# A change to a kernel

A Trainium2 kernel in raw Bass. Each change is traced through the code before it is run; then its result is given, and at the end why.

## The inputs

From the reference program:

~~~python
D_MODEL = 1024
BATCH = 1
SEQ = 512
DEPTH = 4
N_MIXERS = 3
N_FOX_LAYERS = (DEPTH + 2) // 3
N_GLA_LAYERS = (DEPTH + 1) // 3
N_GDN_LAYERS = DEPTH // 3
RMS_EPS = 1e-6
FOX_HEADS = 8
FOX_HEAD_DIM = D_MODEL // FOX_HEADS
FOX_WIDTH = FOX_HEADS * FOX_HEAD_DIM
FOX_BLOCK = 128
FOX_FGATE_BIAS = 3.0
FOX_IN_DIM = 4 * FOX_WIDTH + FOX_HEADS
GLA_HEADS = 4
GLA_KEY_DIM = D_MODEL // 2 // GLA_HEADS
GLA_VAL_DIM = D_MODEL // GLA_HEADS
GLA_WIDTH = GLA_HEADS * GLA_VAL_DIM
GLA_RANK = 16
GLA_TAU = 16.0
GLA_CHUNK = 64
GLA_IN_DIM = 2 * GLA_HEADS * GLA_KEY_DIM + 2 * GLA_WIDTH + GLA_RANK
GDN_QK_HEADS = 4
GDN_V_HEADS = 8
GDN_HEAD_DIM = D_MODEL // GDN_V_HEADS
GDN_WIDTH = GDN_V_HEADS * GDN_HEAD_DIM
GDN_CONV = 4
GDN_CHUNK = 64
GDN_CONV_DIM = 2 * GDN_QK_HEADS * GDN_HEAD_DIM + GDN_WIDTH
GDN_IN_DIM = GDN_CONV_DIM + GDN_WIDTH + 2 * GDN_V_HEADS
DEPTH_2 = 2
CHUNK = 64
Q_BLOCK = 128
N_MIXERS_2 = 2
ATTN_HEADS = 8
ATTN_HEAD_DIM = 64
ROPE_DIM = ATTN_HEAD_DIM // 4
def setup_inputs(seed=0):
    out = dict(first_inputs(seed))
    for name, value in second_inputs(seed + 1).items():
        if name != "x":
            out[name + "_2"] = value
    return out
def setup_inputs(seed=0):
    import zlib
    import numpy as np
    out = dict(_drawn_inputs(seed))
    spreads = {}
    factors = {'fox_q_gain': 8.0,
     'fox_k_gain': 8.0,
     'gla_o_gain': 3.705,
     'gdn_o_gain': 5.068,
     'attn_lambda_q1_2': 171.264,
     'attn_lambda_q2_2': 8.0,
     'attn_lambda_k2_2': 8.0,
     'attn_subln_g_2': 126.862,
     'attn_lambda_k1_2': 8.0}
    for name, (base, spread) in spreads.items():
        noise = np.random.default_rng([zlib.crc32(name.encode()), seed]).standard_normal(out[name].shape)
        drawn = base * np.exp(spread * noise) if base else spread * noise
        out[name] = jnp.asarray(drawn.astype(out[name].dtype))
    for name, factor in factors.items():
        out[name] = (out[name] * factor).astype(out[name].dtype)
    return out
~~~

## The kernel

This version passes the check below. Parts that the changes do not touch are left out, as marked.

~~~python
from contextlib import ExitStack
import concourse.bass as bass
import numpy as np
from concourse import mybir
F32 = mybir.dt.float32
F32R = mybir.dt.float32r
BF16 = mybir.dt.bfloat16
ALU = mybir.AluOpType
ACT = mybir.ActivationFunctionType
AX = mybir.AxisListType.X
P = 128
SEQ = 512
D = 1024
TT = SEQ // P
KT = D // P
COLS = 512
HALF = 4
D_FF = 2816
FT = D_FF // P
FOX_HEADS = 8
# ... lines 21 to 24 left out
ATTN_HEADS = 8
CHUNK = 64
RMS_EPS = 1e-6
LN_EPS = 1e-5
# ... lines 29 to 34 left out
DVE_STEPS = (1, 4, 7, 9, 11, 14, 17)
LAST_STEP = 17
BUILD_TURNS = 5
# ... lines 38 to 43 stand in the diff
    steps = []
    for c in range(2, 16):
        steps += [(c, 0), (c, 1)]
# ... lines 47 to 56 left out
def rotary_tables():
    half = 8
# ... lines 59 to 73 left out
def plan(layers):
    stages = []
    at = dict(pair=0, full=0, filled=0, act=0, dve=0, gated=0, small=0, loads=0, rms=0, roots=0,
              squares=0, norms=0, added=0, mixer={})
    def stage(kind, pairs=0, panels=0, full=0, filled=0, act=0, dve=0, gated=0,
              small=0, loads=0, rms=0, roots=0, squares=0, norms=0, added=0, **more):
        st = dict(kind=kind, panels=panels, n_full=full, n_act=act, n_dve=dve, **{k: at[k] for k in at if k != "mixer"})
        st.update(more)
        st["nth"] = at["mixer"].get(kind, 0)
        at["mixer"][kind] = st["nth"] + 1
        before = stages[-1] if stages else None
        st["free0"] = (st["act"], st["dve"])
        if before and before["kind"] in ("project", "ffn_up") and kind in ("project", "ffn_up", "join"):
            st["free0"] = (st["act"] - before["n_act"] // before["panels"], st["dve"] - before["n_dve"] // before["panels"])
        st["after_fill"] = [s["kind"] for s in stages if s["kind"] not in ("prep", "loads")][-1:] in (["fill"], ["join"])
        st["mixer"] = [s["kind"] for s in stages if s["kind"] not in ("prep", "loads")][-1:] in (
            [["fox"], ["gla"], ["gdn"], ["attn"]])
        earlier = [s["norm"] for s in stages if "norm" in s]
        st["source"] = "xn" if earlier[-1:] == ["rms"] else "x"
        stages.append(st)
        for key, n in (("pair", pairs), ("full", full), ("filled", filled), ("act", act), ("dve", dve),
                       ("gated", gated), ("small", small), ("loads", loads), ("rms", rms),
                       ("roots", roots), ("squares", squares), ("norms", norms), ("added", added)):
            at[key] += n
    def fill(norm, which=0):
        stage("fill", filled=8, dve=8, norm=norm, which=which, rms=int(norm == "rms"),
              roots=TT * (norm != "plain"), last=False)
    def join(weights, layer, keep, norm, which, last=False):
# ... lines 102 to 108 stand in the diff
        plain = layers[n + 1] == "attn"
        join(weights, layer, 1.0, "plain" if plain else "rms", n + 1)
    def loads(n):
        if n < len(layers) and layers[n] in PREP_LOADS:
            stage("loads", layer_kind=layers[n], layer=layers[:n].count(layers[n]), loads=PREP_LOADS[layers[n]])
    def project(weights, layer, col, panels, rows, by, to, gated=0, sides=()):
        stage("project", pairs=panels, panels=panels, full=3 * panels, weights=weights, layer=layer, col=col,
              rows=rows, by=by, to=to, sides=sides, nth_layer=0, act=4 * panels * (by == "act"), dve=4 * panels * (by == "dve"), gated=gated)
    n_fox = n_ffn = 0
    loads(0)
    for n, name in enumerate(layers):
# ... lines 120 to 134 left out
        if name == "gdn":
            stage("prep", layer_kind="gdn", layer=0, small=1)
            project("gdn_w_in", 0, 0, 4, False, "dve", "conv", sides=(None, "gdn logits", "gdn turned", "gdn sums"))
            stage("gdn", layer=0, pairs=2, full=6, gated=KT, squares=16, norms=2, roots=2)
            loads(n + 1)
            mixed(n, "gdn_w_out", 0)
        if name == "attn":
# ... lines 142 to 149 stand in the diff
            project("conv_w_in_2", 0, D, 2, False, "act", "copy A")
            project("conv_w_in_2", 0, 2 * D, 2, False, "dve", "gated conv")
            project("conv_w_in_2", 0, 0, 2, False, "dve", "gate G", gated=KT)
            join("conv_w_out_2", 0, ALPHA, "ln1", n_ffn)
# ... lines 154 to 160 left out
def six_mixer_stack(nc, t, out):
# ... lines 162 to 164 left out
    with ctx:
        base = -(-nc.sbuf_base // 64) * 64
        KB = 1024
        def sb(name, offset_kb, shape, dt=F32):
            return nc.alloc_sbuf_tensor_at(name, shape, dt, offset=base + int(offset_kb * KB))
        raw = sb("weights_raw", 0, [P, 2, HALF, COLS])
        w_hi = sb("weights_high", 16, [P, 2, HALF, COLS], F32R)
# ... lines 172 to 176 left out
        buf_b = sb("B", 112, [P, 8, SEQ])
        buf_c = sb("C", 128, [P, 8, SEQ])
        buf_d = sb("D", 144, [P, 8, SEQ])
        c_rows = buf_c[:].rearrange("p (t c) n -> p t (c n)", t=TT)
        g_hi = sb("gated_high", 160, [P, KT, SEQ], F32R)
        g_lo = sb("gated_low", 176, [P, KT, SEQ], F32R)
# ... lines 183 to 189 left out
        C0 = 200
        N_CONSTS = 8
        ident = sb("identity", C0, [P, P])
# ... lines 193 to 199 left out
        soft = sb("softmax_statistics", C0 + 2.875, [P, 32])
# ... lines 201 to 204 left out
        cols = sb("columns", C0 + 4.5, [P, 96])
        vec = sb("vectors", C0 + 4.875, [P, 64])
        logf = sb("log_forget", 118, [P, SEQ])
        logf_e = sb("log_forget_part", 120, [P, SEQ])
# ... lines 209 to 220 stand in the diff
        lam_rows = sb("lambda_vectors", C0 + 5.375, [P, 4, 64])
        lam_work = sb("lambda_work", C0 + 6.375, [P, 64])
        low_rank = sb("gate_low_rank", 160, [P, SEQ])
# ... lines 224 to 248 left out
        selector = sb("row_selector", 192, [P, 16, P])
        gated_conv = sb("gated_convolution", 198, [P, SEQ])
        q_t = sb("queries", 160, [P, FOX_HEADS, SEQ])
        k_t = sb("keys", 176, [P, FOX_HEADS, SEQ])
# ... lines 253 to 259 left out
        cum_split = sb("cumulated_high_and_low", 196, [P, SEQ], F32R)
        def norm_scratch(name, offset_kb):
# ... lines 262 to 268 stand in the diff
        bank = [ctx.enter_context(nc.psum_tensor(f"bank{n}", [P, SEQ], F32)) for n in range(8)]
        def sem(name):
# ... lines 271 to 278 left out
        dve_freed = sem("banks_freed_by_dve")
# ... lines 280 to 290 left out
        gated_raw = sem("gated_raw_done")
        gated_high = sem("gated_high_done")
        gated_low = sem("gated_low_done")
# ... lines 294 to 303 left out
        rows_r = sem("norm_rows_done")
        fox = {n: sem("fox_" + n) for n in (
            "consts", "logits", "log", "cum_rows", "cum_split", "squares", "sums", "rows", "rows_turned", "q_taken", "k_taken",
# ... lines 307 to 314 stand in the diff
            "inner_full", "inner", "out_full", "out_taken", "update", "state", "z_taken", "spread")}
        gdn = {n: sem("gdn_" + n) for n in (
            "silu", "rows", "turned", "logits", "logs", "g", "sums", "columns", "exps", "factors", "spread", "qk_ready", "keys_full",
            "keys_rows", "z_taken", "values_full", "values_rows", "selector", "norm_spread")}
# ... lines 319 to 331 left out
        def prep_loads(st):
            kind, layer = st["layer_kind"], st["layer"]
# ... lines 334 to 357 left out
        def gated_tile(st, h):
            if st["kind"] == "project":
                return gated_conv
            if st["kind"] == "fox":
                return fox_gated[:, h % 2]
            n = "gdn out" if st["kind"] == "gdn" else st["kind"]
            return scratch_at[n]["gated" if h % 2 == 0 else "gated_second"]
# ... lines 365 to 371 left out
        def wait_bank(eng, st, j, b):
            if b < 3:
                eng.wait_ge(bank_full, st["full"] + 3 * j + b + 1)
            else:
                eng.wait_ge(w_used[1], st["pair"] + j + 1)
        block = ctx.enter_context(nc.Block())
        @block.sync
        def _(sp):
            for tt in range(TT):
                sp.dma_start(x[:, tt], t["x"][0, tt * P:tt * P + P]).then_inc(x_loaded[tt], 16)
            def load_slot(pair, odd, parts):
                if not (isinstance(pair, int) and pair == 0):
                    sp.wait_ge(w_split, 8 * pair - 4 + 4 * odd)
                for dst, src in parts:
                    sp.dma_start(raw[:, odd][dst], src).then_inc(w_loaded[odd], 16)
            for st in stages:
                if st["kind"] == "project":
# ... lines 389 to 395 left out
                    panel(st["pair"], slice(st["col"], st["col"] + COLS))
                    if st["panels"] > 2:
                        with sp.Fori(1, st["panels"]) as j:
# ... lines 399 to 406 stand in the diff
                                ((slice(None), slice(2 * m, 2 * m + 2)),
                                 w[:, HALF * odd + 2 * m:HALF * odd + 2 * m + 2, col:col + COLS]) for m in range(2)])
                if st["kind"] == "ffn_up":
                    half = COLS // 2
# ... lines 411 to 434 left out
        def _(pool):
            pool.memset(ident[:], 0.0).then_inc(pool_step, 1)
# ... lines 437 to 467 left out
        def _(pe):
            pe.wait_ge(consts, N_CONSTS)
            def all_free(st):
                for s, n in ((act_freed, st["act"]), (dve_freed, st["dve"])):
                    if n:
                        pe.wait_ge(s, n)
# ... lines 474 to 619 left out
            def piece(pair, b, odd, dst, rows):
                for k in range(HALF):
                    if b == 0:
                        pe.wait_ge(w_split, 8 * pair + 4 * odd + k + 1)
                    kt = HALF * odd + k
                    if rows:
                        sides = [v[:, kt, b * P:b * P + P] for v in (xt_hi, xt_lo)], [v[:, odd, k] for v in (w_hi, w_lo)]
                    else:
                        sides = [v[:, odd, k, b * P:b * P + P] for v in (w_hi, w_lo)], [v[:, kt] for v in (xt_hi, xt_lo)]
                    ins = three(dst[:], *sides, kt == 0, kt == KT - 1)
                if b == 3:
                    ins.then_inc(w_used[odd], 1)
                elif odd:
                    ins.then_inc(bank_full, 1)
            def norm_sums(st, rows, n_rows, dst, base=0, norm=0):
                squares = scratch(st, norm)["squares"]
                for k, row in enumerate(rows):
                    pe.wait_ge(squares_done, st["squares"] + base + k + 1)
                    ins = pe.matmul(dst[0:n_rows], pick[:, 15 - row:15 - row + n_rows], squares[:, k % 2],
                                    start=k == 0, stop=k == len(rows) - 1)
                    ins.then_inc(squares_used, 1)
            def spread(st, n, counter, freed, n_rows, dst, norm=0):
                if n >= 4:
                    pe.wait_ge(gated_raw, st["gated"] + freed(n))
                pe.matmul(dst[:], selector[0:n_rows, n], scratch(st, norm)["reciprocals"][0:n_rows], start=True, stop=True).then_inc(counter, 1)
            for st in stages:
# ... lines 646 to 653 left out
                if kind == "join":
                    slots, n_slots = st["slots"], len(st["slots"])
                    hi, lo = (h_hi, h_lo) if st["up"] else (g_hi, g_lo)
                    def slot_is_split(n):
                        k0, k = slots[n]
                        if st["up"]:
                            pe.wait_ge(h_low, FT * st["layer"] + k0 + k)
                        else:
                            pe.wait_ge(gated_low, st["gated"] - KT + k0 + k)
                    def add_slot(n, b, opens=False):
# ... lines 664 to 667 left out
                        for j, m in order:
                            if opens:
                                pe.wait_ge(w_split, 8 * (st["pair"] + n // 2) + 4 * (n % 2) + 2 * m + j + 1)
                            first, last = n == 0 and m == 0, n == n_slots - 1 and m == k - 1
# ... lines 672 to 676 left out
                    for n in range(n_slots - 2):
                        slot_is_split(n)
                        order = (2, 3, 0, 1) if st["up"] and n == 0 else range(TT)
                        for m, b in enumerate(order):
                            if n == 0 and m == 0:
                                for s, v in zip((act_freed, dve_freed), st["free0"]):
                                    if v:
                                        pe.wait_ge(s, v)
# ... lines 685 to 690 stand in the diff
                                    pe.wait_ge(gated_raw, st["gated"])
                            ins = add_slot(n, b, m == 0)
                        ins.then_inc(w_used[n % 2], 1)
# ... lines 694 to 710 left out
                if kind == "fox":
                    def rows_pair(p, half):
                        at, tiles = 8 * (st["pair"] + p), (2 * half, 2 * half + 1)
                        for odd in range(2):
                            for b in tiles:
                                if not odd and p:
                                    pe.wait_ge(fox["rows"], 16 * nth + 4 * p + b - 3)
                                elif not odd:
                                    pe.wait_ge(dve_freed, st["dve"] - 6 + 2 * b)
                                    if b == 0 and st["act"]:
                                        pe.wait_ge(act_freed, st["act"])
                                for k in range(HALF):
                                    if b == 0:
                                        pe.wait_ge(w_split, at + 4 * odd + k + 1)
                                    kt = HALF * odd + k
# ... lines 726 to 754 left out
                    def scores(n):
# ... lines 756 to 758 left out
                        dst, keys = bank[2 + n % 3], (i + 1) * P
# ... lines 760 to 772 left out
                    def weigh(h):
# ... lines 774 to 780 left out
                        ins.then_inc(fox["out_full"], 1)
                    for p in range(4):
# ... lines 783 to 789 left out
                        if p == 0:
                            pe.wait_ge(dve_freed, st["dve"])
# ... lines 792 to 798 left out
                    n_all = FOX_HEADS * TT
# ... lines 800 to 804 left out
                    for n in range(n_all):
# ... lines 806 to 809 left out
                        turn(n)
                        if n % TT == 3 and n > TT:
# ... lines 812 to 825 stand in the diff
                                .then_inc(diff["scores"], 1)
# ... lines 827 to 861 stand in the diff
                            pe.wait_ge(gla["z_taken"], c - 1)
                        piece(st["pair"] + c // 4, c % 4, odd, bank[c % 2], False)
                    pe.wait_ge(dve_freed, st["dve"] - 4)
# ... lines 865 to 868 left out
                    pe.wait_ge(gla["keys"], GLA_HEADS)
# ... lines 870 to 885 left out
                    for tt in range(TT):
# ... lines 887 to 889 left out
                        if tt:
                            pe.wait_ge(gla["out_taken"], 2 * tt)
# ... lines 892 to 1096 left out
        def _(act):
            steps = [0]
            def link(ins):
                steps[0] += 1
                ins.then_inc(act_step, 1)
                act.wait_ge(act_step, steps[0])
# ... lines 1103 to 1112 left out
            def weights_high(pair, odd):
                if isinstance(pair, int) and pair >= n_pairs:
                    return
                used = [] if isinstance(pair, int) and pair == 0 else [(w_used[odd], pair)]
                wait_all(act, (w_loaded[odd], 32 * (pair + 1)), *used)
                act.activation(w_hi[:, odd], raw[:, odd], ACT.Copy).then_inc(w_high, 1)
            def high(st, h):
                if st["kind"] == "project":
                    act.wait_ge(dve_freed, st["dve"] + h + 1)
                else:
                    act.wait_ge(gated_raw, st["gated"] + h + 1)
                act.activation(g_hi[:, h], gated_tile(st, h)[:], ACT.Copy).then_inc(gated_high, 1)
            def root(st, n, ap):
                act.wait_ge(root_in, st["roots"] + n + 1)
                act.activation(ap, ap, ACT.Sqrt).then_inc(root_out, 1)
            def square_tiles(st, tiles, base=0, norm=0):
                squares = scratch(st, norm)["squares"]
                for k, src in enumerate(tiles):
                    n = st["squares"] + base + k
                    if k >= 2 or base == 2:
                        act.wait_ge(squares_used, n - 1)
                    o = squares[:, k % 2] if len(src.shape) == 2 else \
                        squares[:, k % 2].rearrange("p (t n) -> p t n", t=TT)
                    act.activation(o, src, ACT.Square).then_inc(squares_done, 1)
# ... lines 1137 to 1165 left out
            for st in stages:
# ... lines 1167 to 1252 left out
                if kind == "fox":
# ... lines 1254 to 1266 left out
                    def exponentials(n):
# ... lines 1268 to 1271 left out
                        keys = (i + 1) * P
# ... lines 1273 to 1298 left out
                    for p in range(4):
# ... lines 1300 to 1309 left out
                        if p == 0:
# ... lines 1311 to 1313 left out
                            act.activation(e, e, ACT.Ln, bias=1.0).then_inc(fox["log"], 1)
# ... lines 1315 to 1317 left out
                    n_all = FOX_HEADS * TT
# ... lines 1319 to 1333 left out
                    take_out(FOX_HEADS - 1)
                    for h in range(4, FOX_HEADS):
                        high(st, h)
# ... lines 1337 to 1342 stand in the diff
                        for c in range(2):
                            act.wait_ge(diff["max"], 2 * n + c + 1)
# ... lines 1345 to 1378 stand in the diff
                        act.activation(buf_d[:, n], bank[n % 2][:], ACT.Silu).then_inc(gla["z_taken"], 1)
                    take_gate(0)
                    take_gate(1)
                    for tt in range(TT):
                        act.wait_ge(gla["keys_turned"], tt + 1)
                        if tt == 0:
                            act.wait_ge(gla["keys"], GLA_HEADS)
                        act.activation(k_rows[:, tt], bank[4 + tt % 2][:], ACT.Copy).then_inc(gla["keys_rows"], 1)
                    for tt in range(TT):
                        for g in range(2):
                            act.wait_ge(gla["out_full"], 2 * tt + g + 1)
                            act.activation(buf_a[:, 4 * g:4 * g + 4, tt * P:tt * P + P],
                                           bank[4 + g][:].rearrange("p (n l) -> p n l", l=P), ACT.Copy)\
                                .then_inc(gla["out_taken"], 1)
# ... lines 1393 to 1398 left out
                    act.wait_ge(gla["out_taken"], 2 * TT)
# ... lines 1400 to 1411 left out
                if kind == "gdn":
# ... lines 1413 to 1441 left out
                    def take_step(tt, g, n):
# ... lines 1443 to 1446 left out
                        dst = {1: x2, 2: x3, 3: x4, 5: x1, 6: x2, 8: x3, 10: x4, 11: x1, 12: x3, 13: x4, 15: x1,
# ... lines 1448 to 1467 left out
        def _(dve):
            steps = [0]
            def link(ins):
                steps[0] += 1
                ins.then_inc(dve_step, 1)
                dve.wait_ge(dve_step, steps[0])
            def low(st, h):
                dve.wait_ge(gated_high, st["gated"] + h + 1)
                dve.tensor_tensor(g_lo[:, h], gated_tile(st, h)[:], g_hi[:, h].bitcast(F32), ALU.subtract).then_inc(gated_low, 1)
            def newton(u, y, t):
                link(dve.tensor_tensor(t, y, y, ALU.mult))
                link(dve.scalar_tensor_tensor(t, t, -0.5, u, ALU.mult, ALU.mult))
                return dve.scalar_tensor_tensor(y, t, 1.5, y, ALU.add, ALU.mult)
# ... lines 1481 to 1485 left out
            def norm_rows(st, src, n_rows, count, eps, norm=0, base=0, n_squares=16):
                dve.wait_ge(squares_used, st["squares"] + base + n_squares)
                u, y, t = [scratch(st, norm)[n][0:n_rows] for n in ("mean_squares", "reciprocals", "newton")]
                link(dve.tensor_scalar(u, src[0:n_rows], 1.0 / count, eps, ALU.mult, ALU.add))
                rsqrt(st, norm, u, t, y, t).then_inc(rows_r, 1)
            def make_selector(counter, n=16):
                dve.tensor_copy(selector[:, 0:n], ident[:, 0:n].unsqueeze(2).to_broadcast([P, n, P]))\
                    .then_inc(counter, 1)
# ... lines 1494 to 1520 left out
            def by_tile(ap):
                return ap.rearrange("p (t n) -> p t n", t=TT)
# ... lines 1523 to 1547 left out
                    dve.tensor_tensor_scan(x_, resets[:], a_, 0.0, ALU.mult, ALU.add).then_inc(gla["sums"], 1)
# ... lines 1549 to 1571 left out
            for st in stages:
                kind, nth = st["kind"], st["nth"]
                if kind in ("fill", "join"):
# ... lines 1575 to 1624 left out
                    def add(tt):
# ... lines 1626 to 1664 left out
                if kind == "project":
                    to = st["to"]
                    for j in range(st["panels"]):
                        if j < len(st.get("sides", ())) and st["sides"][j]:
                            side(st, st["sides"][j], j % 2)
                        for b in range(4 if st.get("by", "dve") == "dve" else 0):
# ... lines 1671 to 1673 left out
                            if to in ("A", "B", "C"):
                                dst = {"A": buf_a, "B": buf_b, "C": buf_c}[to]
                                o = c_rows[:, b, COLS * j:COLS * j + COLS] if st["rows"] else dst[:, n]
                                dve.tensor_copy(o, src[:]).then_inc(dve_freed, 1)
                            if to.startswith("rotary"):
                                scale = 64 ** -.5 if to[-1] == "A" else 1.0
                                dst = (buf_a if to[-1] == "A" else buf_b)[:, n]
                                dve.tensor_copy(rotary_in[:], src[:]).then_inc(dve_freed, 1)
                                dve.wait_ge(dve_freed, st["dve"] + n + 1)
                                link(dve.stream_shuffle(rotary_sin[:], rotary_in[:], SWAP))
# ... lines 1684 to 1690 stand in the diff
                                for k in range(3):
                                    s = 3 - k
                                    ins = dve.scalar_tensor_tensor(y[:, s:], src[:, :SEQ - s],
# ... lines 1694 to 1697 left out
                                ins.then_inc(dve_freed, 1)
                            if to == "gated conv":
# ... lines 1700 to 1702 left out
                                dve.tensor_tensor(buf_a[:, n], buf_a[:, n], src[:], ALU.mult).then_inc(dve_freed, 1)
                                dve.wait_ge(dve_freed, st["dve"] + n + 1)
                                taps(buf_b[:, n], buf_a[:, n], [cols[:, 8 * k + n:8 * k + n + 1] for k in range(3)])
                            if to == "gate G":
                                if n:
                                    low(st, n - 1)
                                    dve.wait_ge(gated_low, st["gated"] + n)
                                dve.tensor_tensor(gated_conv[:], buf_b[:, n], src[:], ALU.mult).then_inc(dve_freed, 1)
                    if to == "gate G":
                        low(st, KT - 1)
                if kind == "ffn_up":
                    def up(j, four, first=False):
                        for m in range(2):
                            if m == 0:
                                dve.wait_ge(bank_full, st["full"] + 3 * j + 3)
# ... lines 1718 to 1722 left out
                            dve.tensor_tensor(hidden[:, m], gate_act[:, m], bank[4 * four + 2 + m][:], ALU.mult)\
                                .then_inc(dve_freed, 1)
# ... lines 1725 to 1734 left out
                if kind == "fox":
# ... lines 1736 to 1791 left out
                        dve.tensor_scalar(p, p, s, None, ALU.mult).then_inc(fox["normed"], 1)
                    def take_values(c):
                        p, b = 4 + c // 4, c % 4
                        wait_bank(dve, st, p, b)
                        half = p // 6
                        dve.tensor_copy(c_rows[:, b, COLS * half:COLS * half + COLS], bank[c % 2][:])\
                            .then_inc(fox["v_taken"], 1)
                    def gate(h):
                        dve.wait_ge(fox["silu"], 2 * nth + 1 + h // 4)
                        dve.wait_ge(fox["out_taken"], 8 * nth + h + 1)
                        if h >= 2:
                            dve.wait_ge(gated_low, st["gated"] + h - 1)
                        dve.tensor_tensor(fox_gated[:, h % 2], buf_d[:, h], q_t[:, h], ALU.mult).then_inc(gated_raw, 1)
# ... lines 1805 to 1815 left out
                    n_all = FOX_HEADS * TT
# ... lines 1817 to 1828 left out
                    for h in range(4, FOX_HEADS):
                        gate(h)
                        if h > 4:
# ... lines 1832 to 1838 stand in the diff
                    link(dve.tensor_scalar(lam_work[:, 2:3], lam_work[:, 2:3], LAM_INIT, None, ALU.subtract))
                    neg_lam = lam_work[:, 2:3]
                    def pair_max(n):
                        for c in range(2):
                            k = 2 * (n % 2) + c
# ... lines 1844 to 1850 stand in the diff
                        k = 2 * (n % 2)
                        link(dve.reciprocal(soft[:, 8 + k:10 + k], soft[:, 4 + k:6 + k]))
                        link(dve.tensor_tensor(soft[:, 12 + k:13 + k], soft[:, 9 + k:10 + k], neg_lam, ALU.mult))
                        p0, p1 = [pair_probs[:, n % 2, c, 0:(n % TT + 1) * P] for c in range(2)]
# ... lines 1855 to 1876 stand in the diff
                        dve.wait_ge(gla["decays"], 2 * h + 2)
                        link(dve.scalar_tensor_tensor(buf_b[:, h], buf_a[:, h], float(P) ** -.5, decayed[:, h],
                                                      ALU.mult, ALU.mult))
# ... lines 1880 to 1882 left out
                        dve.tensor_tensor(o, k, d_[:, :, CHUNK - 1:CHUNK].to_broadcast([P, 8, CHUNK]), ALU.mult)\
                            .then_inc(gla["keys"], 1)
# ... lines 1885 to 1890 left out
                    for c in range(7):
                        if c % 2 == 0 and c // 2 + 1 < TT:
                            if c >= 2:
                                dve.wait_ge(gla["out_full"], c - 2)
# ... lines 1895 to 2073 left out
~~~

## The check

Each version is built for the chip and then run in the instruction-level simulator with its race detector on. The run must end, and the outputs must be finite and agree with the reference within bounds. A version can fail by a data race, a semaphore race, a deadlock, NaN or inf, wrong values, a read of memory that it has not written, or a refusal by the build. The simulator fills memory that was never written with NaN and refuses most reads of bytes that still belong to an earlier tile.

## Change 1, to the kernel above

~~~diff
--- before.py
+++ after.py
@@ -38,6 +38,7 @@
 TURNS = BUILD_TURNS + LAST_STEP
 RECURRENCE_TURNS = (1, 3, 6, 9)
 GLA_FILLERS = {0: (2, 0), 1: (2, 1), 2: (3, 0), 3: (3, 1), 5: (4, 0), 6: (4, 1)}
+VALUE_STEPS = {0: (4, 0), 1: (4, 1), 4: (5, 0), 5: (5, 1), 8: (6, 0), 9: (6, 1), 12: (7, 0), 13: (7, 1)}
 FOX_COLS = (0, COLS, D, D + COLS, 2 * D, 3 * D, 2 * D + COLS, 3 * D + COLS)
 FOX_ROWS = (True, True, True, True, True, False, True, False)
 def fox_fillers():
@@ -102,7 +103,7 @@
         kts = FT if weights.startswith("ffn") else KT
         sizes = [1, 1] + [2] * 10 if kts == FT else [2] * 4
         slots = [(sum(sizes[:n]), k) for n, k in enumerate(sizes)]
-        stage("join", fox=n_fox + 1 if weights.startswith("fox") else 0, pairs=len(slots) // 2, full=2 * TT - 1, filled=0 if last else 8, dve=0 if last else 8,
+        stage("join", fox=n_fox + 1 if weights.startswith("fox") else 0, attn=weights.startswith("attn"), pairs=len(slots) // 2, full=2 * TT - 1, filled=0 if last else 8, dve=0 if last else 8,
               weights=weights, layer=layer, keep=keep, norm=norm, which=which, rms=int(norm == "rms"),
               roots=TT * (norm != "plain"), added=2 * TT, slots=slots, last=last, up=weights.startswith("ffn"))
     def mixed(n, weights, layer):
@@ -142,8 +143,7 @@
             stage("prep", layer_kind="attn", layer=0)
             project("attn_w_qkv_2", 0, 0, 2, False, "dve", "rotary A")
             project("attn_w_qkv_2", 0, D, 2, False, "dve", "rotary B")
-            project("attn_w_qkv_2", 0, 2 * D, 2, True, "act", "copy C")
-            stage("attn", gated=KT, squares=8, norms=1, roots=1)
+            stage("attn", layer=0, pairs=2, full=6, gated=KT)
             join("attn_w_o_2", 0, ALPHA, "ln1", n_ffn)
         if name == "conv":
             stage("prep", layer_kind="conv", layer=0)
@@ -209,12 +209,10 @@
         every_one = sb("scan_ones", 122, [P, SEQ])
         cum_rows = sb("cumulated_rows", C0 + 5.375, [P, SEQ])
         pick = sb("column_pick", C0 + 7.375, [P, 31])
-        q_n = sb("q_normalised", 64, [P, 2, SEQ])
-        k_n = sb("k_normalised", 68, [P, 2, SEQ])
-        squares = sb("squares", 72, [P, 2, SEQ])
-        probs = sb("probs", 76, [P, 2, SEQ])
-        probs_t = sb("probs_transposed", 80, [P, 2, TT, SEQ])
-        pair_probs = sb("pair_probs", 64, [P, 2, 2, SEQ])
+        pair_probs = sb("pair_probs", 176, [P, 2, 2, SEQ])
+        pair_probs_t = sb("pair_probs_transposed", 192, [P, 2, SEQ])
+        pair_squares = sb("pair_squares", 196, [P, 2, SEQ])
+        pair_norms = sb("pair_norms", C0 + 6.875, [P, 4, 32])
         rotary = sb("rotary_tables", 192, [P, 2, SEQ])
         rotary_in = sb("rotary_source", 196, [P, SEQ])
         rotary_sin = sb("rotary_shuffled", 198, [P, SEQ])
@@ -262,7 +260,7 @@
             return {"squares": sb(name + "_squares", offset_kb, [P, 2, SEQ]),
                     **{n: sb(f"{name}_{n}", offset_kb + at, [P, SEQ]) for n, at in (
                         ("gated_second", 4), ("gated", 6), ("reciprocals", 8), ("mean_squares", 10), ("newton", 12))}}
-        scratch_at = {"attn": norm_scratch("attn", 64), "gla": norm_scratch("gla", 112),
+        scratch_at = {"gla": norm_scratch("gla", 112),
                       "gdn": norm_scratch("gdn", 160), "gdn out": norm_scratch("gdn_out", 64)}
         def scratch(st, norm=0):
             return scratch_at[st["kind"] + (" out" if norm else "")]
@@ -307,8 +305,8 @@
             "v_taken", "z_taken", "silu", "scores", "exps", "normed", "max", "turned", "turned_used", "out_full",
             "out_taken")}
         diff = {n: sem("attn_" + n) for n in (
-            "selector", "lam_in", "lam_out", "scores", "max", "exps", "mixed", "turned", "turned_used", "out_full",
-            "out_taken", "spread")}
+            "lam_in", "lam_out", "rotated", "v_taken", "scores", "max", "exps", "mixed", "turned", "turned_used", "weighed",
+            "out_taken", "squares", "sums", "logs", "roots", "normed", "rows", "rows_turned")}
         fox_rsqrt = sem("fox_head_norms_done")
         gla = {n: sem("gla_" + n) for n in (
             "low_rows", "gates", "abs", "log", "sums", "decays", "keys", "keys_turned", "keys_rows",
@@ -399,8 +397,9 @@
                             panel(st["pair"] + j, bass.ds(st["col"] + COLS * j, COLS))
                     else:
                         panel(st["pair"] + 1, slice(st["col"] + COLS, st["col"] + 2 * COLS))
-                if st["kind"] in ("fox", "gla", "gdn"):
-                    w = t[st["kind"] + "_w_in"][st["layer"]].rearrange("(kt p) n -> p kt n", p=P)
+                if st["kind"] in ("fox", "gla", "gdn", "attn"):
+                    w = t["attn_w_qkv_2" if st["kind"] == "attn" else st["kind"] + "_w_in"][st["layer"]]\
+                        .rearrange("(kt p) n -> p kt n", p=P)
                     for p, col in enumerate(FOX_COLS if st["kind"] == "fox" else (2 * D, 2 * D + COLS)):
                         for odd in range(2):
                             load_slot(st["pair"] + p, odd, [
@@ -685,6 +684,9 @@
                             if n == 0 and st["mixer"] and st["fox"]:
                                 done = (("z_taken", 8), ("exps", 32), ("turned_used", 32), ("out_taken", 8))[m]
                                 pe.wait_ge(fox[done[0]], done[1] * st["fox"])
+                            elif n == 0 and st["attn"]:
+                                done = (("exps", 64), ("exps", 64), ("out_taken", 8), ("rows_turned", 8))[b]
+                                pe.wait_ge(diff[done[0]], done[1])
                             elif n == 0 and m == 2:
                                 all_free(st)
                                 if st["mixer"]:
@@ -812,14 +814,17 @@
                             weigh(n // TT - 1)
                     weigh(FOX_HEADS - 1)
                 if kind == "attn":
-                    all_free(st)
+                    def value_piece(c, odd):
+                        if not odd and c >= 4:
+                            pe.wait_ge(diff["v_taken"], max(4, c))
+                        piece(st["pair"] + c // 4, c % 4, odd, bank[min(c, 4)], True)
                     def pair_scores(n):
                         h, i = divmod(n, TT)
-                        if n >= 3:
-                            pe.wait_ge(diff["exps"], 2 * n - 4)
+                        if n >= 2:
+                            pe.wait_ge(diff["exps"], 2 * n - 2)
                         keys = (i + 1) * P
                         for c in range(2):
-                            dst, rows = bank[2 * (n % 3) + c], slice(CHUNK * c, CHUNK * c + CHUNK)
+                            dst, rows = bank[2 * (n % 2) + c], slice(CHUNK * c, CHUNK * c + CHUNK)
                             pe.matmul(dst[:, 0:keys], buf_a[rows, h, i * P:i * P + P], buf_b[rows, h, 0:keys],
                                       start=True, stop=False)
                             pe.matmul(dst[:, i * P:keys], ident_b[:], mask2_b[:], start=False, stop=True)\
@@ -827,35 +832,48 @@
                     def turn_pair(n):
                         i = n % TT
                         pe.wait_ge(diff["mixed"], n + 1)
-                        if n:
-                            pe.wait_ge(diff["turned_used"], n)
+                        if n >= 2:
+                            pe.wait_ge(diff["turned_used"], n - 1)
                         for k in range(i + 1):
-                            ins = pe.transpose(bank[6][:, k * P:k * P + P],
+                            ins = pe.transpose(bank[6 + n % 2][:, k * P:k * P + P],
                                                pair_probs[:, n % 2, 0, k * P:k * P + P], ident[:])
                         ins.then_inc(diff["turned"], 1)
-                    def weigh_values(h):
-                        pe.wait_ge(diff["turned_used"], TT * (h + 1))
-                        if h:
+                    def weigh_values(n):
+                        h, i = divmod(n, TT)
+                        pe.wait_ge(diff["turned_used"], n + 1)
+                        pe.wait_ge(diff["v_taken"], 4 if h < 4 else 8)
+                        if h and i == 0:
                             pe.wait_ge(diff["out_taken"], h)
-                        for k in range(TT):
-                            ins = pe.matmul(bank[7][:, k * P:], c_rows[:, k, h * P:h * P + P],
-                                            probs_t[:, h % 2, k, k * P:], start=k == 0, stop=k == TT - 1)
-                        ins.then_inc(diff["out_full"], 1)
+                        for k in range(i + 1):
+                            ins = pe.matmul(bank[5][:, i * P:i * P + P], pair_probs_t[:, n % 2, k * P:k * P + P],
+                                            c_rows[:, k, h * P:h * P + P], start=k == 0, stop=k == i)
+                        ins.then_inc(diff["weighed"], 1)
+                    pe.wait_ge(dve_freed, st["dve"] - 4)
+                    for c in range(4):
+                        for odd in range(2):
+                            value_piece(c, odd)
+                    all_free(st)
+                    pe.wait_ge(diff["rotated"], 16)
                     n_all = ATTN_HEADS * TT
-                    pair_scores(0)
-                    pair_scores(1)
+                    for n in range(2):
+                        pe.wait_ge(diff["v_taken"], 2 * n + 2)
+                        pair_scores(n)
                     for n in range(n_all):
+                        if n in VALUE_STEPS:
+                            value_piece(*VALUE_STEPS[n])
+                        turn_pair(n)
                         if n + 2 < n_all:
                             pair_scores(n + 2)
-                        turn_pair(n)
-                        if n % TT == 1 and n > TT:
-                            weigh_values(n // TT - 1)
-                    weigh_values(ATTN_HEADS - 1)
-                    norm_sums(st, list(range(8)), 8, bank[2])
-                    pe.wait_ge(diff["selector"], 1)
-                    pe.wait_ge(rows_r, st["norms"] + 1)
+                        if n:
+                            weigh_values(n - 1)
+                    weigh_values(n_all - 1)
                     for h in range(ATTN_HEADS):
-                        spread(st, h, diff["spread"], lambda n: n - 3, 8, bank[4 + h % 4])
+                        pe.wait_ge(diff["normed"], h + 1)
+                        if h >= 2:
+                            pe.wait_ge(gated_low, st["gated"] + h - 1)
+                        for k in range(TT):
+                            ins = pe.transpose(bank[6 + h % 2][:, k * P:k * P + P], buf_d[:, h, k * P:k * P + P], ident[:])
+                        ins.then_inc(diff["rows_turned"], 1)
                 if kind == "gla":
                     def gate_piece(c, odd):
                         if not odd and c >= 2:
@@ -1337,6 +1355,11 @@
                 if kind == "attn":
                     act.wait_ge(diff["lam_in"], 1)
                     act.activation(lam_work[:, 0:2], lam_work[:, 0:2], ACT.Exp).then_inc(diff["lam_out"], 1)
+                    def take_value(c):
+                        wait_bank(act, st, c // 4, c % 4)
+                        half = c // 4
+                        act.activation(c_rows[:, c % 4, COLS * half:COLS * half + COLS], bank[min(c, 4)][:], ACT.Copy)\
+                            .then_inc(diff["v_taken"], 1)
                     def pair_exponentials(n):
                         i = n % TT
                         keys = (i + 1) * P
@@ -1345,34 +1368,56 @@
                             if n >= 2:
                                 act.wait_ge(diff["turned"], n - 1)
                             k = 2 * (n % 2) + c
-                            act.activation(pair_probs[:, n % 2, c, 0:keys], bank[2 * (n % 3) + c][:, 0:keys], ACT.Exp,
+                            act.activation(pair_probs[:, n % 2, c, 0:keys], bank[2 * (n % 2) + c][:, 0:keys], ACT.Exp,
                                            bias=soft[:, k:k + 1], accum_out=soft[:, 4 + k:5 + k])\
                                 .then_inc(diff["exps"], 1)
                     def take_pair(n):
-                        h, i = divmod(n, TT)
+                        keys = (n % TT + 1) * P
                         act.wait_ge(diff["turned"], n + 1)
-                        if h >= 2 and i == 0:
-                            act.wait_ge(diff["out_full"], h - 1)
-                        act.activation(probs_t[:, h % 2, 0:i + 1, i * P:i * P + P],
-                                       bank[6][:, 0:(i + 1) * P].rearrange("p (k n) -> p k n", n=P), ACT.Copy)\
+                        if n >= 2:
+                            act.wait_ge(diff["weighed"], n - 1)
+                        act.activation(pair_probs_t[:, n % 2, 0:keys], bank[6 + n % 2][:, 0:keys], ACT.Copy)\
                             .then_inc(diff["turned_used"], 1)
                     def take_out(h):
-                        act.wait_ge(diff["out_full"], h + 1)
-                        act.activation(buf_d[:, h], bank[7][:], ACT.Copy).then_inc(diff["out_taken"], 1)
+                        act.wait_ge(diff["weighed"], TT * h + TT)
+                        act.activation(buf_d[:, h], bank[5][:], ACT.Copy).then_inc(diff["out_taken"], 1)
+                        act.wait_ge(diff["out_taken"], h + 1)
+                        if h >= 2:
+                            act.wait_ge(diff["sums"], h - 1)
+                        act.activation(pair_squares[:, h % 2], buf_d[:, h], ACT.Square).then_inc(diff["squares"], 1)
+                    def roots(batch):
+                        u, y = [pair_norms[:, m, (0, 24)[batch]:(24, 32)[batch]] for m in (0, 1)]
+                        act.wait_ge(diff["logs"], batch + 1)
+                        link(act.activation(y, u, ACT.Ln))
+                        act.activation(y, y, ACT.Exp, scale=-0.5).then_inc(diff["roots"], 1)
+                    take_value(0)
+                    take_value(1)
+                    take_value(2)
+                    weights_high(st["pair"] + 1, 0)
+                    take_value(3)
+                    weights_high(st["pair"] + 1, 1)
                     n_all = ATTN_HEADS * TT
                     for n in range(n_all):
                         pair_exponentials(n)
                         if n:
                             take_pair(n - 1)
+                        if n - 1 in VALUE_STEPS:
+                            c, odd = VALUE_STEPS[n - 1]
+                            if odd:
+                                take_value(c)
+                            if c == 7:
+                                weights_high(st["pair"] + 2, odd)
                         if n % TT == 2 and n > TT:
                             take_out(n // TT - 1)
+                        if n == 30:
+                            roots(0)
                     take_pair(n_all - 1)
                     take_out(ATTN_HEADS - 1)
-                    act.wait_ge(diff["out_taken"], ATTN_HEADS)
-                    square_tiles(st, [buf_d[:, h] for h in range(ATTN_HEADS)])
-                    root(st, 0, scratch(st)["newton"][0:8])
+                    roots(1)
                     for h in range(ATTN_HEADS):
-                        high(st, h)
+                        act.wait_ge(diff["rows_turned"], h + 1)
+                        act.activation(g_hi[:, h], bank[6 + h % 2][:], ACT.Identity, scale=cols[:, 1:2])\
+                            .then_inc(gated_high, 1)
                 if kind == "gla":
                     def take_gate(n):
                         wait_bank(act, st, n // 4, n % 4)
@@ -1684,7 +1729,8 @@
                                 link(dve.scalar_tensor_tensor(dst, rotary_in[:], scale, rotary[:, 0], ALU.mult, ALU.mult))
                                 link(dve.scalar_tensor_tensor(rotary_sin[:], rotary_sin[:], scale, rotary[:, 1],
                                                               ALU.mult, ALU.mult))
-                                link(dve.tensor_tensor(dst, dst, rotary_sin[:], ALU.add))
+                                dve.tensor_tensor(dst, dst, rotary_sin[:], ALU.add).then_inc(diff["rotated"], 1)
+                                dve.wait_ge(diff["rotated"], n + (9 if to[-1] == "B" else 1))
                             if to == "conv":
                                 y = buf_a[:, n] if n < 8 else buf_b[:, n - 8]
                                 link(dve.tensor_scalar(y, src[:], cols[:, 48 + n:49 + n], None, ALU.mult))
@@ -1832,7 +1878,6 @@
                             low(st, h - 1)
                     low(st, FOX_HEADS - 1)
                 if kind == "attn":
-                    make_selector(diff["selector"])
                     dve.wait_ge(diff["lam_out"], 1)
                     link(dve.scalar_tensor_tensor(lam_work[:, 2:3], lam_work[:, 0:1], -1.0, lam_work[:, 1:2],
                                                   ALU.mult, ALU.add))
@@ -1844,7 +1889,7 @@
                             dve.wait_ge(diff["scores"], 2 * n + c + 1)
                             if n >= 2:
                                 dve.wait_ge(diff["exps"], 2 * (n - 2) + c + 1)
-                            dve.tensor_reduce(soft[:, k:k + 1], bank[2 * (n % 3) + c][:, 0:(n % TT + 1) * P], AX,
+                            dve.tensor_reduce(soft[:, k:k + 1], bank[2 * (n % 2) + c][:, 0:(n % TT + 1) * P], AX,
                                               ALU.max, negate=True).then_inc(diff["max"], 1)
                     def mix(n):
                         dve.wait_ge(diff["exps"], 2 * n + 2)
@@ -1855,22 +1900,48 @@
                         link(dve.tensor_scalar(p1, p1, soft[:, 12 + k:13 + k], None, ALU.mult))
                         dve.scalar_tensor_tensor(p0, p0, soft[:, 8 + k:9 + k], p1, ALU.mult, ALU.add)\
                             .then_inc(diff["mixed"], 1)
+                    def sum_heads(h):
+                        dve.wait_ge(diff["squares"], h + 1)
+                        dve.reduce_sum(pair_norms[:, 0, TT * h:TT * h + TT], by_tile(pair_squares[:, h % 2]), AX)\
+                            .then_inc(diff["sums"], 1)
+                    def mean_squares(batch):
+                        u = pair_norms[:, 0, (0, 24)[batch]:(24, 32)[batch]]
+                        dve.wait_ge(diff["sums"], (6, 8)[batch])
+                        dve.tensor_scalar(u, u, 1.0 / P, LN_EPS, ALU.mult, ALU.add).then_inc(diff["logs"], 1)
+                    def norm_factors(batch):
+                        u, y, w = [pair_norms[:, m, (0, 24)[batch]:(24, 32)[batch]] for m in range(3)]
+                        dve.wait_ge(diff["roots"], batch + 1)
+                        link(newton(u, y, w))
+                    def normalise(h):
+                        o = by_tile(buf_d[:, h])
+                        if h < 6:
+                            dve.wait_ge(diff["squares"], h + 1)
+                        y = pair_norms[:, 1, TT * h:TT * h + TT].unsqueeze(2).to_broadcast([P, TT, P])
+                        dve.tensor_tensor(o, o, y, ALU.mult).then_inc(diff["normed"], 1)
                     n_all = ATTN_HEADS * TT
                     pair_max(0)
                     for n in range(n_all):
                         if n + 1 < n_all:
                             pair_max(n + 1)
                         mix(n)
-                    norm_rows(st, bank[2], 8, P, LN_EPS, n_squares=8)
+                        if n % TT == 0 and n >= 2 * TT:
+                            sum_heads(n // TT - 2)
+                        if n == 29:
+                            mean_squares(0)
+                        if n == 31:
+                            norm_factors(0)
+                    normalise(0)
+                    normalise(1)
+                    sum_heads(6)
+                    sum_heads(7)
+                    mean_squares(1)
+                    norm_factors(1)
                     for h in range(ATTN_HEADS):
-                        dve.wait_ge(diff["spread"], h + 1)
-                        if h >= 2:
-                            dve.wait_ge(gated_low, st["gated"] + h - 1)
-                        dve.scalar_tensor_tensor(gated_tile(st, h)[:], buf_d[:, h], cols[:, 1:2], bank[4 + h % 4][:],
-                                                 ALU.mult, ALU.mult).then_inc(gated_raw, 1)
-                        if h:
-                            low(st, h - 1)
-                    low(st, ATTN_HEADS - 1)
+                        if h + 2 < ATTN_HEADS:
+                            normalise(h + 2)
+                        dve.wait_ge(gated_high, st["gated"] + h + 1)
+                        dve.scalar_tensor_tensor(g_lo[:, h], bank[6 + h % 2][:], cols[:, 1:2], g_hi[:, h].bitcast(F32),
+                                                 ALU.mult, ALU.subtract).then_inc(gated_low, 1)
                 if kind == "gla":
                     dve.wait_ge(w_used[1], st["pair"])
                     for h in range(GLA_HEADS):
~~~

### Trace

1. Hunks in order.
- `VALUE_STEPS` schedules value pieces (c, odd) at loop trips 0, 1, 4, 5, 8, 9, 12, 13.
- `join` gets an `attn` flag. The value projection moves into the attn stage (`pairs=2, full=6, gated=KT`), and the squares, norms and roots counts go.
- SBUF: `pair_probs` 176, `pair_probs_t` 192, `pair_squares` 196, `pair_norms` C0+6.875; the old tiles at 64 to 80 go, with the attn scratch.
- Semaphores in `diff`: rotated, v_taken, weighed, squares, sums, logs, roots, normed, rows, rows_turned.
- SP loads attn weights from column 2*D.
- The join's first slot waits on exps 64, exps 64, out_taken 8, rows_turned 8.
- PE: value pieces in banks 0 to 4, scores in banks 0 to 3, turns in 6/7, outputs in 5, final transposes in 6/7.
- ACT and DVE: matching consumers, row-wise norms, and g_hi/g_lo written from banks 6/7. The rotary add increments `rotated`.

2. Space. `pair_probs` is 8 KiB, 176 to 184. `pair_probs_t` is 192 to 196 and `pair_squares` 196 to 200. `pair_norms` is 512 bytes, C0+6.875 to 7.375, and meets `pick` exactly; `lam_work` ends at 6.625. `pair_probs` overlays g_lo heads 0 to 3, but g_lo[:, 0] is written after gated_high, after rows_turned, after every `turn_pair`. The rotary tables lie under `pair_probs_t`, whose first write follows turned 1, mixed 1 and the DVE's waits on `rotated`. No clash.

3. Counters. rotary A gives rotated 1 to 8 (n+1) and B gives 9 to 16 (n+9); PE waits for 16. attn no longer increments `gated_raw` while `gated` still grows by 8. Who waits on it later? The project form of `high` uses `dve_freed`, `gate G` increments no gated_raw either, and the attn join takes its own branch. The printed lines show no stuck waiter after attn.

4. Value pieces. c=0..3 go to banks 0 to 3 after `dve_freed >= st["dve"]-4`; bank_full rises for b=0..2 and w_used for b=3, as `wait_bank` expects. ACT takes 0, 1, 2, issues weights_high(pair+1, 0), takes 3, issues the odd half. c=4 uses bank 4 at trips 0 and 1 and needs v_taken 4; ACT takes it at its n=2. c=5 needs v_taken 5. c=7 runs at trips 12 and 13, and weights_high(pair+2, odd) at ACT trips 13 and 14 waits on w_used already reachable. This does not block.

5. Scores. `pair_scores(n)` waits exps 2n-2, the last exp of n-2, which had the same banks 2*(n%2)+c. n=0 waits v_taken 2 (banks 0, 1) and n=1 waits 4 (banks 2, 3). `pair_exponentials(n)` waits turned n-1, so the probs slot of n-2 is read. Matches.

6. Could head changes deadlock? PE trip 5: value (5,1), turn 5, scores 7, then weigh 4, which waits out_taken 1. ACT reaches `take_out(0)` at n=6 after exponentials 6 (scores 6 issued at PE trip 4), take_pair(5) (turned 6 already issued) and take_value(5) (issued at the start of trip 5). It waits weighed 4, given at PE trip 4. The cycle does not close. At n=31 weigh 30 needs turned_used 31, from ACT trip 31; weigh 31 needs `take_pair(31)` after the loop.

7. Bank 5. Each i writes its own 128 columns, with start at k=0. By the Trainium skill's PSUM page, first_mm clears bits and not data, and the earlier column groups are already complete, so their values survive. Next head's i=0 waits out_taken h.

8. Norms. sum_heads(0..5) run at DVE trips 8, 12, ..., 28; squares 6 comes from ACT n=26. mean_squares(0) at 29 sees sums 6, roots(0) at ACT n=30 sees logs 1, norm_factors(0) at DVE 31 sees roots 1. The tail: sums 8, logs 2, roots 2. `take_out(7)` waits sums 6, and that slot's previous head is 5. normalise(0..5) waits squares h+1; 6 and 7 follow sum_heads. Columns 0:24 and 24:32 are separate batches. All counts agree.

9. Final transposes. PE h waits normed h+1, and for h>=2 gated_low base+h-1, that is the DVE read of h-2 from the same bank. ACT reads `bank[6 + h % 2]` into g_hi; DVE, after gated_high h+1, reads the same bank into g_lo. At h=7 PE has waited only gated_low base+6. The DVE reads of bank 6 for h=6 and bank 7 for h=7, and their ACT reads, are therefore still open when PE leaves attn.

10. What orders those reads before the join rewrites banks 6 and 7? The join has 4 row tiles by 2 column halves, so all 8 banks are accumulators. The fox waits (z_taken, exps, turned_used, out_taken for m=0..3) suggest banks 2b and 2b+1; `add_slot`'s bank choice itself is left out, but any mapping of eight outputs reaches 6 and 7 in the first slot. `slot_is_split(0)` waits `gated_low, st["gated"] - KT + 2`, only heads 0 and 1. b=0,1 wait exps 64; b=2 waits out_taken 8; b=3 waits `rows_turned` 8.

11. `rows_turned` is incremented by `ins.then_inc(diff["rows_turned"], 1)` on PE's own transposes. It says that banks 6/7 were filled, not that ACT and DVE have read them. Does a w_split wait cover it? The join's first weights are made high by weights_high(pair+2, odd) at ACT trips 13 and 14, long before; the instruction that increments w_split is left out, but no printed DVE line after the g_lo loop stands before it. free0 concerns earlier bank counts. Slot 1 wants gated_low base+4, also too few, and comes after.

12. The removed branch for attn was `all_free` plus `pe.wait_ge(gated_raw, st["gated"])` at m=2, which held until the DVE had read all of banks 4 to 7. The new chain has no counterpart: nothing equivalent to gated_low base+8 precedes b=3. So PE's start matmul into banks 6 and 7 is unordered with the DVE reads for h=6 and h=7, and with the ACT reads for h=7. The PSUM page states that a TensorE write and a reader on one bank and quadrant must be guarded by a semaphore. The matmuls for b=0..2 give time, not order.

13. Other places: banks 0 to 3 are closed by exps 64, bank 5 by out_taken 8, bank 4 by v_taken 8 in weigh_values. ACT Identity with a column scale from PSUM is legal, and the DVE op has one PSUM tensor input.

14. Weighing: no deadlock or bad count appears in the attn body. The single fault is the join's last first-slot wait, met on every schedule as an unordered pair on banks 6/7. A race report there is the forecast; the doubt lies in the left-out join lines.

Verdict before the run: it fails with a data race (chance of passing: 13 in 100).

### Result

The version failed with a data race.

~~~text
PsumBankConflict: PSUM bank conflict (core 0): PE WRITE(bank6) and the earlier Activation READ(bank6) both use PSUM bank 6, partitions 0-31, and nothing orders them: the earlier instruction is Activation instruction #814 and engine PE is only synchronized with Activation instructions through #813.
Prior Instruction I-14125 : ACT Activation wait:S[attn_rows_turned]>=7 out=[dt.float32r@gated_high_59_set+3072:[[4096, 128], [1, 512]]] in=[dt.float32@bank6_set:[[512, 128], [1, 512]], 0, dt.float32@columns_81_set+1:[[96, 128], [1, 1]], 0] func=ActivationFunctionType.Identity  update:S[gated_high_done]++1
Current Instruction I-8453 :  PE Matmult wait:S[attn_rows_turned]>=8 out=[dt.float32@bank6_set:[[512, 128], [1, 512]]] in=[dt.float32r@weights_high_50_set:[[4096, 128], [1, 512]], dt.float32r@gated_high_59_set+384:[[4096, 128], [1, 128]]] start_tensor_calc=True stop_tensor_calc=False tile_size=(128, 128) tile_position=(0, 0) 
~~~

## Trying a fix

Steps 9 to 12 found it. ACT #814, waiting `attn_rows_turned` >= 7, is the h=6 copy from bank6. The PE write waits only >= 8 on its own transposes; its `gated_high` offset 384 marks b=3. The repair needs the last consumer: `gated_low` at the join's `st["gated"]` means all eight DVE reads, each behind its ACT read.

~~~diff
--- before.py
+++ after.py
@@ -686,6 +686,6 @@
                                 pe.wait_ge(fox[done[0]], done[1] * st["fox"])
                             elif n == 0 and st["attn"]:
-                                done = (("exps", 64), ("exps", 64), ("out_taken", 8), ("rows_turned", 8))[b]
-                                pe.wait_ge(diff[done[0]], done[1])
+                                done = ((diff["exps"], 64), (diff["exps"], 64), (diff["out_taken"], 8), (gated_low, st["gated"]))[b]
+                                pe.wait_ge(*done)
                             elif n == 0 and m == 2:
                                 all_free(st)
~~~

The attn stage adds 8 to `gated`, so the join's wait asks for exactly its eight `gated_low` increments. The last needs `gated_high` 8, hence the transposes already issued by PE; no wait cycle closes. Both readers of banks 6 and 7 then precede b=3, while `exps`, `v_taken` and `out_taken` cover banks 0 to 5. No space changes. The remaining risk is a later fault in left-out join or preparation lines, or wrong values hidden until now. Chance of passing: 86 in 100.

The patched version passed the check.

The run confirms that the `gated_low` wait orders the reported read and that the version then passes in the simulator; it was not run on a chip. The patch cures the fault by ordering PE after both readers. It gives up the start of the join's b=3 matmuls while the last `g_lo` heads are still unwritten. Bank 7 as the other b=3 target rests on the left-out lines of `add_slot`; the message shows only bank 6.

## Why change 1 failed

The deciding rule is from the Trainium skill's PSUM page: two engines that use one bank and quadrant need semaphore order. The eighth `rows_turned`, raised by PE's own transposes, says nothing of the reads of banks 6 and 7 that PE had not waited for. Before the change `pe.wait_ge(gated_raw, st["gated"])` at m=2 put the DVE's reads of the spread norms in banks 4 to 7 before the join's writes. That page says the chip neither arbitrates nor stalls, so an overlap raises `PSUM_COLLISION` and can spoil data.

The trace in hindsight. Steps 9 to 12 decided it. One statement is too narrow: step 12 names only "the ACT reads for h=7". After base+6 the ACT read for h=6 is open too, as step 9 had it. Step 10 rested on the left-out bank choice in `add_slot`; the message bears it out for b=3 and bank 6. Step 11 left `w_split` open; the result shows that nothing there ordered the h=6 read. The patched version changes only this wait, so its pass shows that no second fault that the check catches lay behind the first.

To carry over. When a change replaces the wait before PE reuses PSUM banks, check that the new wait can pass only after every reader of each bank has finished, the last tile's readers included. A count raised by PE's own fill shows this only for the readers that PE had waited for before that fill.
